# A change to a kernel

A Trainium2 kernel in raw Bass. Each change is traced through the code before it is run; then its result is given, and at the end why.

## The inputs

From the reference program:

~~~python
D_MODEL = 2048
BATCH = 1
SEQ = 1024
DEPTH = 1
DEC_BATCH = 8
DEC_SEQ = 16
PAST_LEN = 2048
CHUNK = 64
D_MIX = D_MODEL
D_GROUP = D_MIX // 4
ATT_HEADS = 8
ATT_DH = D_GROUP // ATT_HEADS
BAND = 8
REL_CLIP = 128
ML_HEADS = 4
ML_DH = D_GROUP // ML_HEADS
CONV_W = 3
S5_GROUP_CH = 16
S5_GROUPS = D_GROUP // S5_GROUP_CH
S5_STATE = 64
NORM_EPS = 1e-6
SPLITS = (D_GROUP,) * 4 + (D_GROUP,) * 5 + (2 * ML_HEADS,) + (D_GROUP,) * 4 + (D_GROUP,) * 2
D_IN = 15 * D_GROUP + 2 * ML_HEADS
kernel_name = "hybrid_streaming_encoder_step"
~~~

The reference program's inputs, by name, type and shape:

~~~text
x_prompt: float32 [1, 1024, 2048]
x_sample: float32 [8, 16, 2048]
cache_attn_k: float32 [1, 8, 512, 8, 64]
cache_attn_v: float32 [1, 8, 512, 8, 64]
state_mlstm_C: float32 [1, 8, 4, 128, 128]
state_mlstm_n: float32 [1, 8, 4, 128]
state_mlstm_m: float32 [1, 8, 4]
state_conv: float32 [1, 8, 2, 512]
state_s5_re: float32 [1, 8, 32, 64]
state_s5_im: float32 [1, 8, 32, 64]
norm_g: float32 [1, 2048]
w_in: float32 [1, 2048, 7688]
w_out: float32 [1, 2048, 2048]
attn_rel_bias: float32 [1, 8, 257]
mlstm_b_if: float32 [1, 8]
conv_w: float32 [1, 3, 512]
s5_A_re: float32 [1, 32, 64]
s5_A_im: float32 [1, 32, 64]
s5_log_dt: float32 [1, 32]
s5_B_re: float32 [1, 32, 64, 16]
s5_B_im: float32 [1, 32, 64, 16]
s5_C_re: float32 [1, 32, 16, 64]
s5_C_im: float32 [1, 32, 16, 64]
s5_D: float32 [1, 512]
s5_w_glu: float32 [1, 512, 512]
s5_b_glu: float32 [1, 512]
final_norm_g: float32 [2048]
~~~

## The kernel

This version passes the check below. Parts that the changes do not touch are left out, as marked.

~~~python
import concourse.bass as bass
from concourse import mybir
from contextlib import ExitStack
D = 2048
NP, NSTR, DT = 1024, 8, 16
NS = NSTR * DT
NT = NP + NS
TT = NT // 128
KT = D // 128
GC = NT // 3
BAND_KEYS = 640
SK = 512 + DT
LC = 8
NCP = NP // LC
NCS = NS // LC
NC = NCP + NCS
EPS = 1e-6
NEG = -1e30
TWO_PI = 6.283185307179586
PI_LO = 3.1415925
def T_SU(i, kind): return i
def T_ATT(i, kind): return 4 + 4 * i + kind
def T_MQ(i, kind): return 20 + i
def T_KV(i, kind): return 24 + 2 * i + kind
def T_S5(i, kind): return 32 + 3 * i + kind
def T_CE(i, kind): return 44 + 2 * i + kind
def T_CF(i, kind): return 52 + 2 * i + kind
NTILES = 60
def encoder_program(nc, x_all, w_in_t, w_gate, w_out_t, g_in, g_out, bias_p, bias_s, b_if, m_init,
# ... lines 30 to 33 left out
    F = mybir.dt.float32
    R = mybir.dt.float32r
    I32 = mybir.dt.int32
    ACT = mybir.ActivationFunctionType
    ALU = mybir.AluOpType
    AX = mybir.AxisListType.X
    ds = bass.ds
    def dram(name, shape):
        return nc.dram_tensor(name, shape, F, kind="Internal").ap()
# ... lines 43 to 47 left out
    with top:
        def sem(name):
            return top.enter_context(nc.semaphore(name))
        def sb(stack, name, shape, dt=F):
            return stack.enter_context(nc.sbuf_tensor(name, shape, dt))
# ... lines 53 to 79 left out
        PW = sb(top, "PW", [128, 2, LC + 1, 16])
        E1 = sb(top, "E1", [128, 2, 16])
        s5k = sb(top, "s5k", [128, 3, 16])
        G = top.enter_context(nc.psum_tensor("G", [128, 3, 512], F))
        X = top.enter_context(nc.psum_tensor("X", [128, 5, 512], F))
# ... lines 85 to 145 left out
        u4 = [sb(st4, f"u4{st}", [128, LC, NC]) for st in (0, 1, 3)]
        AC = sb(st4, "AC", [128, 2, 4, LC, 32])
        VT = sb(st4, "VT", [128, 2, LC, 128])
        T1 = VT[:, :, :, :].rearrange("p r t n -> p (r t n)")[:, 0:NT]
        Kt = sb(st4, "Kt", [128, 2, 4, 32])
        E5 = sb(st4, "E5", [128, 2, 4, NCP + 1])
        XS = sb(st4, "XS", [128, 2, 4, NC])
        u4.insert(2, XS[:, :, :, :].rearrange("p r s n -> p (r s) n"))
        wq = sb(st4, "wq", [128, 2, 4, 32])
        BC = sb(st4, "BC", [128, 2, 2, 4, 32])
# ... lines 156 to 158 left out
        SX = wqf[:, 0:128].rearrange("p (o r s n) -> p o r s n", o=2, r=2, s=4)
        FO = wqf[:, 128:200].rearrange("p (r s n) -> p r s n", r=2, s=4)
# ... lines 161 to 163 left out
        WT = sb(st5, "WT", [128, 4, 128])
# ... lines 165 to 175 left out
        EM = sb(st5m, "EM", [128, 4, 128])
        CT = sb(st5m, "CT", [128, 4, 129])
# ... lines 178 to 251 left out
        s5c = sem("s5c")
# ... lines 253 to 259 left out
        x5_mm = sem("x5_mm")
        u4_in = [sem(f"u4_in{st}") for st in range(4)]
        ca_done = sem("ca_done")
        xs_done = sem("xs_done")
        y5_mm = sem("y5_mm")
        t1_done = sem("t1_done")
# ... lines 266 to 310 left out
        kv_out = sem("kv_out")
        def gemm_segs(step, steps, tiles):
            cuts = steps if isinstance(steps, tuple) else [n * 6 * tiles // steps for n in range(steps + 1)]
            for s in range(cuts[step], cuts[step + 1]):
                yield s // 6, (s % 6) // 3, s % 3
        def tail_segs(a, b):
            for s in range(a, b):
                yield T_CF(0, 0) + s // 6, (s % 6) // 3, s % 3
        def glu_pieces(n):
            return (GLU_AT + n // 2, GLU_AT + n // 2 + n % 2)
        def band(g):
            return max(0, g - 4), min(g + 1, 5)
        def pslot(h, t):
            return (3 + h, 128 * t) if t < 4 else (2, 128 * h)
        def yslot(p):
            return (0, 1, 3, 2)[p]
        def outbank(c, a):
            return G[:, a] if c % 2 == 0 else X[:, a]
        class Chain:
            def __init__(self, eng, on, base=0):
                self.eng, self.on, self.base, self.count = eng, on, base, 0
            def __call__(self, ins):
                self.count += 1
                ins.then_inc(self.on, 1)
                self.eng.wait_ge(self.on, self.base + self.count)
        def rows_of_streams(a):
            return a[:, NP:NT].rearrange("p (b t) -> p b t", b=NSTR)
        def conv_in(eng, e, own, f):
            eng.wait_ge(cv_in, 48 * f + 64)
            own(e.tensor_tensor(cub[:, 2:], cv[:, 1, 0:NP], cv[:, 2, 0:NP], ALU.mult))
            own(e.tensor_tensor(cus[:, :, 2:], rows_of_streams(cv[:, 1]), rows_of_streams(cv[:, 2]), ALU.mult))
        def conv_taps(e, own, f):
            outs = (cy[:, 0:NP], rows_of_streams(cy))
            for j in range(3):
                for o, x in zip(outs, (cub[:, j:j + NP], cus[:, :, j:j + DT])):
                    if j == 0:
                        own(e.tensor_scalar(o, x, cw[:, 0, f:f + 1], None, ALU.mult))
                    else:
                        own(e.scalar_tensor_tensor(o, x, cw[:, j, f:f + 1], o, ALU.mult, ALU.add))
        def conv_z(eng, e, own, f):
            eng.wait_ge(cb_in, 32 * f + 32)
            own(e.tensor_tensor(cy, cy, cv[:, 3], ALU.mult))
        def conv_b(e, f):
            e.tensor_tensor(cy, cy, cv[:, 0], ALU.mult).then_inc(cv_done, 1)
        block = top.enter_context(nc.Block())
        @block.sync
        def _(sp):
            def load_w(T, kh):
                sp.wait_ge(w_split, 2 * T + kh + 1)
                sp.dma_start(wr[:, kh], w_in_t[T, :, 8 * kh:8 * kh + 8, :]).then_inc(wraw[kh], 16)
            def store_u(T, j):
                sp.wait_ge(evac_done, 3 * T + j + 4)
                if isinstance(T, int) and T <= T_SU(3, 0):
                    sp.dma_start(uT[T].rearrange("p (i n) -> p i n", i=LC)[:, :, GC // LC * j:GC // LC * (j + 1)],
                                 ev[:, j].rearrange("p (i n) -> p i n", i=LC)).then_inc(u_stored[j], 16)
                else:
                    sp.dma_start(uT[T, :, GC * j:GC * j + GC], ev[:, j]).then_inc(u_stored[j], 16)
            def gemm(T, kh, j, more=True):
                if j == 0 and more:
                    load_w(T + 1, kh)
                if kh == 1:
                    store_u(T, j)
            def stored(T):
                for j in range(3):
                    sp.wait_ge(u_stored[j], 16 * T + 32)
            def gemms(base, step, steps, tiles, last=False):
                for t, kh, j in gemm_segs(step, steps, tiles):
                    gemm(base + t, kh, j, not (last and t == tiles - 1))
            def load_x(t, s):
                sp.wait_ge(xt_mm, 4 * t + 4)
                sp.dma_start(xin[:, s], x_all[ds(t * 128, 128), :]).then_inc(x_in[s], 16)
# ... lines 382 to 409 left out
            def load_pair(i):
                sp.wait_ge(s_mm, 8 * i + 1)
                stored(4 + 4 * i + 1)
                sp.dma_start(aq[:, :], uT[4 + 4 * i, :, 0:NP]).then_inc(qk_in, 16)
                sp.dma_start(ak[:, :], uT[5 + 4 * i, :, 0:NP]).then_inc(qk_in, 16)
                sp.wait_ge(s_add, 8 * i + 1)
                sp.dma_start(abias[:, :, :], bias_p[ds(2 * i, 2)].rearrange("h p n -> p h n")).then_inc(ab_in, 16)
                stored(4 + 4 * i + 2)
                sp.dma_start(av[:, :], uT[6 + 4 * i, :, 0:NP]).then_inc(v_in, 16)
            def load_keys(b):
                sp.wait_ge(s_mm, 33)
                sp.wait_ge(kt_mm, 4 * b + 4)
                sp.dma_start(kc[:, :, :], k_cache[b].rearrange("(t p) n -> p t n", p=128)).then_inc(kc_in, 16)
# ... lines 423 to 436 left out
            sp.wait_ge(gt_dve, GATE_END)
            sp.wait_ge(s5c, S5_PREP)
            load_pair(0)
            gemms(5, 2, 3, 3)
# ... lines 441 to 450 left out
            for n, dst in enumerate((sq, sk, sv, sz)):
                for i in range(4):
                    sp.dma_start(dst[:, i], uT[T_ATT(i, n), :, NP:NT]).then_inc(ss_in, 16)
            sp.dma_start(sbias[:, :], bias_s).then_inc(ss_in, 16)
            def streams(i, last):
                for s in range(2):
                    b = 2 * i + s
                    sp.wait_ge(so_mm, 2 * b + 2)
                    sp.dma_start(vc[:, :, :], v_cache[b].rearrange("(t p) n -> p t n", p=128)).then_inc(vc_in, 16)
                    if not (last and s == 1):
                        load_keys(b + 1)
                    gemms(24 + 2 * i, s, 2, 2)
# ... lines 463 to 470 left out
            def load_u4(f, st):
                for g in range(4):
                    sp.dma_start(u4[st][32 * g:32 * g + 32, g:LC, :],
                                 uT[f, 32 * st:32 * st + 32].rearrange("p (i n) -> p i n", i=LC)[:, 0:LC - g, :]).then_inc(u4_in[st], 16)
            def load_bc(f):
                sp.dma_start(BC[:, 0], s5_b[:, :, ds(4 * f, 4), :]).then_inc(bc_in, 16)
                sp.dma_start(BC[:, 1], s5_c[:, :, ds(4 * f, 4), :]).then_inc(bc_in, 16)
            def load_s0(f):
                sp.dma_start(s0[:, :, :, :], s5_s0[:, :, ds(4 * f, 4), :]).then_inc(s5_in, 16)
                sp.dma_start(dD, s5_d[:, ds(4 * f, 4), :].rearrange("c s n -> c (s n)")).then_inc(s5_in, 16)
            def s5(f, last):
                sp.wait_ge(t1_done, 3 * f + 3)
                load_u4(f, 2)
                gemms(32 + 3 * f, 0, S5_CUTS[f], 3)
                gemms(32 + 3 * f, 1, S5_CUTS[f], 3)
                for n, (t, kh, j) in enumerate(gemm_segs(2, S5_CUTS[f], 3)):
# ... lines 487 to 492 left out
                    gemm(32 + 3 * f + t, kh, j)
                sp.wait_ge(xs_done, f + 2)
                sp.dma_start(s5_last[:, :, ds(4 * f, 4), :], FO).then_inc(g5_stored, 16)
                if not last:
                    load_s0(f + 1)
                sp.wait_ge(t1_done, 3 * f + 6)
                sp.dma_start(gS5[f], T1).then_inc(g5_stored, 16)
                gemms(32 + 3 * f, 3, S5_CUTS[f], 3)
            load_bc(0)
# ... lines 502 to 506 left out
            sp.wait_ge(g5_stored, 144)
            sp.wait_ge(y5_mm, 12)
            def load_chunk(c, s):
                sp.wait_ge(my_done, c + 1)
                for n, heads in enumerate((uT[20:24], uT[24:31:2], uT[25:32:2])):
                    sp.dma_start(mqkv[:, s, n], heads[:, :, ds(c * 128, 128)].rearrange("h p n -> p h n")).then_inc(mq_in[s], 16)
                sp.dma_start(bc[:, s].rearrange("p k h n -> p (k h) n"),
                             rows[:, :, ds(c * 128, 128)].rearrange("k h n -> (k h) n").unsqueeze(0).broadcast_to([128, 8, 128])).then_inc(mq_in[s], 16)
            def mlstm(i):
                for s in range(2):
                    c = 2 * i + s
                    sp.wait_ge(my_done, c + 2)
                    for n in range(2):
                        sp.dma_start(moz[:, n], uT[32 + n:42 + n:3, :, ds(c * 128, 128)].rearrange("h p n -> p h n")).then_inc(mo_in, 16)
                    load_chunk(c + 1, 1 - s)
                    for u in range(3):
                        gemms(44 + 2 * i, 3 * s + u, 6, 2)
                    sp.wait_ge(my_done, c + 3)
                    sp.dma_start(yT[4:8, :, ds(c * 128, 128)].rearrange("h p n -> p h n"), yb[:, :, :]).then_inc(my_stored, 16)
# ... lines 526 to 528 left out
            def pieces(a, b):
                for T, kh, j in tail_segs(a, b):
                    gemm(T, kh, j, T < NTILES - 1)
# ... lines 532 to 574 left out
            def load_conv(f):
                sp.dma_start(cv[:, 1], uT[T_CE(f, 0)]).then_inc(cv_in, 16)
                stored(T_CF(f, 0))
                sp.dma_start(cv[:, 2], uT[T_CF(f, 0)]).then_inc(cv_in, 16)
                sp.dma_start(cus[:, :, 0:2], conv_buf[f]).then_inc(cv_in, 16)
                sp.dma_start(cv[:, 3], uT[T_CE(f, 1)]).then_inc(cb_in, 16)
            def load_conv_b(f):
                stored(T_CF(f, 1))
                sp.dma_start(cv[:, 0], uT[T_CF(f, 1)]).then_inc(cb_in, 16)
            def store_conv(f):
                sp.wait_ge(cv_done, f + 1)
                sp.dma_start(yT[8 + f], cy).then_inc(cv_out, 16)
                sp.dma_start(conv_p[f], cub[:, NP:NP + 2]).then_inc(cv_out, 16)
                sp.dma_start(conv_s[f], cus[:, :, DT:DT + 2]).then_inc(cv_out, 16)
            def load_out_w(t, c, kh):
                for p in range(4 * kh, 4 * kh + 4):
                    sp.wait_ge(olo_done, 32 * t + 8 * c + p + 1)
                    sp.dma_start(orw[:, p % 4], w_out_t[c, :, 2 * p:2 * p + 2, :]).then_inc(ow_in[p % 4], 16)
            def load_y(t, p):
                sp.wait_ge(ylo_done, 4 * t + p + 1)
                sp.dma_start(yr[:, yslot(p)], yT[4 * p:4 * p + 4, :, t * GC:t * GC + GC].rearrange("k p n -> p k n")).then_inc(y_in[p], 16)
# ... lines 596 to 686 left out
        def _(pe):
            mm = nc.tensor.matmul
            tr = nc.tensor.transpose
            def gemm(T, kh, j, first=False):
# ... lines 691 to 704 left out
                elif j == 2:
                    last.then_inc(half0_mm, 1)
            def gemms(base, step, steps, tiles):
                for t, kh, j in gemm_segs(step, steps, tiles):
                    gemm(base + t, kh, j)
            pe.wait_ge(const_done, 13)
            def xpose(t, s):
                pe.wait_ge(xn_done, t + 1)
                for qd in range(4):
                    pe.wait_ge(h_done, 4 * t + qd + 1)
                    for k in range(4):
                        last = tr(X[:, qd, 128 * k:128 * k + 128],
                                  xin[:, s, 512 * qd + 128 * k:512 * qd + 128 * k + 128], ident[:, :])
                    last.then_inc(xt_mm, 1)
# ... lines 719 to 758 left out
            def attention(i, last_pair):
# ... lines 760 to 765 left out
                for g in range(8):
# ... lines 767 to 779 left out
                    for h in range(2):
                        for t in range(nk):
                            bk, c0 = pslot(h, t)
                            last = tr(X[:, bk, c0:c0 + 128], aS[:, g % 2, h, 128 * t:128 * t + 128], ident[:, :])
                    last.then_inc(tp_mm, 1)
                    for t, kh, j in tg[1:2]:
# ... lines 786 to 848 left out
            for f in range(4):
                gemms(32 + 3 * f, 0, S5_CUTS[f], 3)
                pe.wait_ge(sy_done, 9)
                pe.wait_ge(ab_done, f + 1)
                pe.wait_ge(t1_done, 3 * f + 3)
                for ri in range(2):
                    for hf in range(2):
                        for st in range(4):
                            last = tr(X[:, 2 * ri + hf, 128 * st:128 * st + 128],
                                      AC[:, ri, st, 4 - 4 * hf:8 - 4 * hf].rearrange("p t c -> p (t c)"), ident[:, :])
                        last.then_inc(vt5_mm, 1)
                for st in range(4):
                    for t in range(LC):
                        o = X[32 * (t % 4):32 * (t % 4) + 32, 4, 128 * (t // 4) + 32 * st:128 * (t // 4) + 32 * st + 32]
                        mm(o, AC[:, 0, st, t], BC[:, 1, 0, st], start=True, stop=False)
                        last = mm(o, AC[:, 1, st, t], BC[:, 1, 1, st], start=False, stop=True)
                last.then_inc(k5_mm, 1)
                gemms(32 + 3 * f, 1, S5_CUTS[f], 3)
                pe.wait_ge(vt5_ev, 4 * f + 4)
                pe.wait_ge(k5_ev, f + 1)
                for st in range(4):
                    pe.wait_ge(u4_in[st], 64 * f + 64)
                    for ri in range(2):
                        for hf in range(2):
                            for o, n in ((X[:, ri, 128 * st:128 * st + 128], slice(0, NCP)),
                                         (X[:, 4, XS5 + 64 * ri + 16 * st:XS5 + 64 * ri + 16 * st + NCS], slice(NCP, NC))):
                                last = mm(o, VT[:, ri, 4 * hf + st], u4[st][:, 3 + 4 * hf, n], start=(hf == 0), stop=(hf == 1))
                last.then_inc(x5_mm, 1)
                for bk, (i0, i1) in enumerate(Y5_BANKS):
                    for hf in range(2):
                        a = max(i0, 4 * hf)
                        if a < i1:
                            for st in range(4):
                                last = mm(X[32 * st:32 * st + 32, 2 + bk, NC * (a - i0):NC * (i1 - i0)], Kt[:, hf, st],
                                          u4[st][:, a - 4 * hf:i1 - 4 * hf, :].rearrange("p a n -> p (a n)"), start=(hf == 0), stop=False)
                last.then_inc(toep_mm, 1)
                gemms(32 + 3 * f, 2, S5_CUTS[f], 3)
                pe.wait_ge(ca_done, f + 2)
                pe.wait_ge(xs_done, f + 2)
                for bk, (i0, i1) in enumerate(Y5_BANKS):
                    for i in range(i0, i1):
                        for ri in range(2):
                            for st in range(4):
                                last = mm(X[32 * st:32 * st + 32, 2 + bk, NC * (i - i0):NC * (i - i0) + NC],
                                          AC[:, ri, st, i], XS[:, ri, st, :], start=False, stop=(i == i1 - 1 and ri == 1))
                    last.then_inc(y5_mm, 1)
                gemms(32 + 3 * f, 3, S5_CUTS[f], 3)
            def ml_front(qkv, waits):
                waits()
                for h in range(4):
                    last = tr(X[:, 3, 128 * h:128 * h + 128], qkv[2][:, h], ident[:, :])
                last.then_inc(vn_mm, 1)
                for h in range(4):
                    last = tr(X[:, 4, 128 * h:128 * h + 128], qkv[1][:, h], ident[:, :])
                last.then_inc(kn_mm, 1)
                for h in range(4):
                    last = mm(X[:, 0, 128 * h:128 * h + 128], qkv[1][:, h], qkv[0][:, h], start=True, stop=True)
                last.then_inc(st_mm, 1)
            with pe.Fori(0, 4) as i:
                for s in range(2):
                    c = 2 * i + s
                    def waits():
                        pe.wait_ge(t1_done, 15)
                        pe.wait_ge(mq_in[s], 64 * i + 64)
                        pe.wait_ge(ct_done, c + 1)
                        pe.wait_ge(hn_done, c + 1)
                        pe.wait_ge(my_done, c + 2)
# ... lines 916 to 935 left out
            def waits():
                pe.wait_ge(mq_in[0], 64 * 5)
                pe.wait_ge(ct_done, 9)
                pe.wait_ge(hn_done, 9)
                pe.wait_ge(my_done, 10)
            def pieces(a, b):
                for T, kh, j in tail_segs(a, b):
                    gemm(T, kh, j)
# ... lines 944 to 950 left out
            for h in range(4):
                pe.wait_ge(c_in[h % 2], 16 * (h // 2) + 16)
                if h:
                    pe.wait_ge(cu_done, h)
                for hf in range(2):
                    for b in range(4):
                        last = tr(X[:, hf, 128 * b:128 * b + 128], cnat[:, h % 2, 4 * hf + b], ident[:, :])
                    last.then_inc(ctt_mm, 1)
                pieces(HEAD_AT + 3 * h, HEAD_AT + 3 * h + 1)
# ... lines 960 to 962 left out
                for b in (0, 2, 4, 6, 1, 3, 5, 7):
                    pair = slice(32 * (b // 2), 32 * (b // 2) + 32)
                    mm(o[pair], qm[:, 128 * b + 32 * (b // 2):128 * b + 32 * (b // 2) + 32], ct8[:, b], start=(b % 2 == 0), stop=False)
                mm(o, WT[:, h], vn1[:, h], start=False, stop=True).then_inc(tp_done, 1)
                pe.wait_ge(wkm_done, h + 1)
                for hf in range(2):
                    last = mm(X[:, hf], vn1[:, h, 0:128],
                              wkm[:, 4 * hf:4 * hf + 4].rearrange("p b k -> p (b k)"), start=True, stop=True)
                last.then_inc(cu_mm, 1)
                if h:
# ... lines 973 to 1015 left out
        def _(act):
            fn = nc.scalar.activation
            def evac(T, kh, j, func, scale=1.0):
                if kh == 1:
                    act.wait_ge(bank_full, 3 * T + j + 4)
                    act.wait_ge(u_stored[j], 16 * T + 16)
                    fn(ev[:, j], G[:, j, 0:GC], func, scale=scale).then_inc(evac_done, 1)
            def evacs(base, step, steps, funcs):
                for t, kh, j in gemm_segs(step, steps, len(funcs)):
                    evac(base + t, kh, j, *funcs[t])
            COPY, SILU, SIGM = (ACT.Copy,), (ACT.Silu,), (ACT.Sigmoid,)
            def square(t):
                act.wait_ge(x_in[t % 4], 16 * (t // 4) + 16)
                fn(hlo[:, :, 128 * t:128 * t + 128], xin[:, t % 4].rearrange("p (k n) -> p k n", k=KT), ACT.Square,
                   accum_out=stat[:, 0, t:t + 1]).then_inc(sq_done, 1)
            def root(t):
                act.wait_ge(ms_done, t + 1)
                fn(stat[:, 2, t:t + 1], stat[:, 1, t:t + 1], ACT.Sqrt).then_inc(rms_done, 1)
            def high(t):
                for qd in range(4):
                    act.wait_ge(xt_mm, 4 * t + qd + 17)
                    fn(hhi[:, 4 * qd:4 * qd + 4, 128 * t:128 * t + 128], X[:, qd].rearrange("p (k n) -> p k n", k=4),
                       ACT.Copy).then_inc(hhi_done, 1)
# ... lines 1039 to 1047 left out
            def evac_su(T):
                for j in range(3):
                    act.wait_ge(bank_full, 3 * T + j + 4)
                    act.wait_ge(u_stored[j], 16 * T + 16)
                    fn(ev[:, j].rearrange("p (i n) -> p n i", i=LC), G[:, j, 0:GC].rearrange("p (n i) -> p n i", i=LC),
                       ACT.Copy).then_inc(evac_done, 1)
# ... lines 1054 to 1057 left out
            def evac_tile(T, func):
                for kh in range(2):
                    for j in range(3):
                        evac(T, kh, j, func)
# ... lines 1062 to 1085 left out
            def exps(i, g):
                n = 128 * band(g)[1]
                act.wait_ge(s_max, 8 * i + g + 1)
                for h in range(2):
                    last = fn(aS[:, g % 2, h, 0:n], aS[:, g % 2, h, 0:n], ACT.Exp, bias=ast[:, g % 2, h:h + 1],
                              accum_out=ast[:, g % 2, 2 + h:3 + h])
                last.then_inc(e_done, 1)
            def attention(i, last_pair):
                for src, dst in ((k_cache, k_shift), (v_cache, v_shift)):
                    act.dma_start(dst[ds(2 * i, 2)].rearrange("b r n -> r b n"),
                                  src[ds(2 * i, 2), DT:512, :].rearrange("b r n -> r b n")).then_inc(outs_done, 16)
                act.wait_ge(tp_mm, 9 * i + 2)
                fn(avn[:, :, :].rearrange("p a n -> p (a n)"), X[:, 3:5, :].rearrange("p a n -> p (a n)"), ACT.Copy).then_inc(tp_evac, 1)
                for g in range(8):
                    nk = band(g)[1]
                    T, kh = 8 + 4 * i + g // 2, g % 2
                    func = ACT.Silu if g // 2 == 3 and not last_pair else ACT.Copy
                    if g < 7:
                        exps(i, g + 1)
# ... lines 1105 to 1130 left out
                    fn(sS[:, :], sS[:, :], ACT.Exp, bias=sst[:, 0:1], accum_out=sst[:, 1:2]).then_inc(ss_e, 1)
                    act.wait_ge(pt_mm, b + 1)
                    fn(sPT[:, :], X[:, 2], ACT.Copy).then_inc(pt_ev, 1)
                    fn(sPN[:, :], X[0:DT, 3, 0:128], ACT.Copy).then_inc(pt_ev, 1)
                    scale = (128 ** -0.5, 1.0)[s]
                    evac(24 + 2 * i + s, 1, 0, ACT.Copy, scale)
                    act.wait_ge(so_mm, 2 * b + 4)
                    fn(sO, X[:, 4, 0:128], ACT.Copy).then_inc(pt_ev, 1)
                    evac(24 + 2 * i + s, 1, 1, ACT.Copy, scale)
                    evac(24 + 2 * i + s, 1, 2, ACT.Copy, scale)
            for f in range(4):
                evacs(32 + 3 * f, 0, S5_CUTS[f], [SIGM, SILU, SILU])
                for e in range(4):
                    act.wait_ge(vt5_mm, 4 * f + e + 1)
                    fn(VT[:, e // 2, 4 * (e % 2):4 * (e % 2) + 4].rearrange("p a n -> p (a n)"), X[:, e],
                       ACT.Copy).then_inc(vt5_ev, 1)
                evacs(32 + 3 * f, 1, S5_CUTS[f], [SIGM, SILU, SILU])
                evacs(32 + 3 * f, 2, S5_CUTS[f], [SIGM, SILU, SILU])
                for bk, (i0, i1) in enumerate(Y5_BANKS):
                    act.wait_ge(y5_mm, 3 * f + bk + 1)
                    fn(T1[:, NC * i0:NC * i1], X[:, 2 + bk, 0:NC * (i1 - i0)], ACT.Gelu_apprx_tanh).then_inc(t1_done, 1)
                evacs(32 + 3 * f, 3, S5_CUTS[f], [SIGM, SILU, SILU])
            with act.Fori(0, 4) as i:
                for s in range(2):
                    c = 2 * i + s
                    evacs(44 + 2 * i, 3 * s, 6, [COPY, SILU])
                    act.wait_ge(vn_mm, c + 1)
                    fn(vn1[:, :, 0:128], X[:, 3].rearrange("p (h n) -> p h n", h=4), ACT.Copy).then_inc(vn_done, 1)
                    act.wait_ge(d_done, c + 1)
                    fn(EM[:, :, :], EM[:, :, :], ACT.Exp).then_inc(em_done, 1)
                    for u in (1, 2):
                        evacs(44 + 2 * i, 3 * s + u, 6, [COPY, SILU])
            def pieces(a, b):
                for T, kh, j in tail_segs(a, b):
                    evac(T, kh, j, ACT.Copy)
            pieces(0, 1)
            act.wait_ge(vn_mm, 9)
            fn(vn1[:, :, 0:128], X[:, 3].rearrange("p (h n) -> p h n", h=4), ACT.Copy).then_inc(vn_done, 1)
            act.wait_ge(d_done, 9)
# ... lines 1170 to 1172 left out
            for h in range(4):
                if h:
                    act.wait_ge(tp_done, h)
                for hf in range(2):
                    act.wait_ge(ctt_mm, 2 * h + hf + 1)
                    fn(ct8[:, 4 * hf:4 * hf + 4, 0:128], X[:, hf].rearrange("p (b n) -> p b n", b=4),
                       ACT.Copy).then_inc(ctt_ev, 1)
                pieces(HEAD_AT + 3 * h, HEAD_AT + 3 * h + 3)
# ... lines 1181 to 1189 left out
            def high_y(t, kh):
                for p in (2 * kh, 2 * kh + 1):
                    act.wait_ge(y_in[p], 16 * t + 16)
                    if p < 2:
                        act.wait_ge(ou_mm, 4 * t + 1)
                    else:
                        act.wait_ge(ob_mm, 12 * t + 1)
                    fn(yhi[:, 4 * p:4 * p + 4], yr[:, yslot(p)], ACT.Copy).then_inc(yhi_done, 1)
            def high_w(t, c, kh):
                for p in range(4 * kh, 4 * kh + 4):
                    act.wait_ge(ow_in[p % 4], 16 * (8 * t + 2 * c + kh) + 16)
                    if kh == 0:
                        act.wait_ge(ou_mm, 4 * t + c + 1)
                    else:
                        act.wait_ge(ob_mm, 12 * t + 3 * c + 1)
                    fn(ohi[:, kh, 2 * (p % 4):2 * (p % 4) + 2], orw[:, p % 4], ACT.Copy).then_inc(ohi_done, 1)
            def high(t, c):
                for kh in range(2):
                    if c == 0:
                        high_y(t, kh)
                    high_w(t, c, kh)
# ... lines 1211 to 1229 left out
        def _(dve):
            v = nc.vector
            tt, stt, tsc, cp = v.tensor_tensor, v.scalar_tensor_tensor, v.tensor_scalar, v.tensor_copy
            MUL, ADD, SUB, MAX, MIN = ALU.mult, ALU.add, ALU.subtract, ALU.max, ALU.min
            dve.wait_ge(g_loaded, 16)
            def mean(t):
                dve.wait_ge(sq_done, t + 1)
                tsc(stat[:, 1, t:t + 1], stat[:, 0, t:t + 1], 1.0 / D, EPS, MUL, ADD).then_inc(ms_done, 1)
            def rstd(t):
                dve.wait_ge(rms_done, t + 1)
                v.reciprocal(stat[:, 3, t:t + 1], stat[:, 2, t:t + 1]).then_inc(rstd_done, 1)
            def norm(t):
                dve.wait_ge(rstd_done, t + 1)
                stt(xin[:, t % 4], xin[:, t % 4], stat[:, 3, t:t + 1], gb[:, :], MUL, MUL).then_inc(xn_done, 1)
            def low(t):
                for qd in range(4):
                    dve.wait_ge(hhi_done, 4 * t + qd + 1)
                    sl = (slice(None), slice(4 * qd, 4 * qd + 4), slice(128 * t, 128 * t + 128))
                    tt(hlo[sl], X[:, qd].rearrange("p (k n) -> p k n", k=4), hhi[sl].bitcast(F), SUB).then_inc(h_done, 1)
            for t in range(2):
# ... lines 1250 to 1294 left out
            def per_chunk(out, a, small):
                for sl, n, so in ((slice(0, NP), 128, slice(0, 8)), (slice(NP, NT), DT, slice(8, 16))):
                    g(tt(out[:, sl].rearrange("p (c n) -> p c n", n=n), a[:, sl].rearrange("p (c n) -> p c n", n=n),
                         small[:, so].unsqueeze(2).broadcast_to([4, 8, n]), ADD))
# ... lines 1299 to 1308 left out
            C3 = TWO_PI - C1 - C2
            def reduce_angle(dst, src, whole):
                c5(tsc(smi[:, :], src, 1.0 / TWO_PI, None, MUL))
                c5(cp(whole, smi[:, :]))
                c5(stt(dst, whole, -C1, src, MUL, ADD))
                c5(stt(dst, whole, -C2, dst, MUL, ADD))
                c5(stt(dst, whole, -C3, dst, MUL, ADD))
                c5(tsc(dst, dst, -PI_LO, PI_LO, MAX, MIN))
            def quarter_turn(dst, src):
                c5(tsc(dst, src, -1.0, None, MUL))
                c5(tt(dst, dst, src, MAX))
                return tsc(dst, dst, -1.0, TWO_PI / 4, MUL, ADD)
# ... lines 1321 to 1380 left out
            def normalise(i, g):
                n = 128 * band(g)[1]
                dve.wait_ge(e_done, 8 * i + g + 1)
                v.reciprocal(ast[:, g % 2, 4:6], ast[:, g % 2, 2:4]).then_inc(r_done, 1)
                dve.wait_ge(r_done, 8 * i + g + 1)
                for h in range(2):
                    last = tsc(aS[:, g % 2, h, 0:n], aS[:, g % 2, h, 0:n], ast[:, g % 2, 4 + h:5 + h], None, MUL)
                last.then_inc(p_done, 1)
            def attention(i, last_pair):
                for g in range(8):
# ... lines 1391 to 1399 left out
                    dve.wait_ge(o_mm, 8 * i + g + 1)
                    qs = slice(128 * g, 128 * g + 128)
                    tt(az[:, qs], X[:, 4, 0:128], az[:, qs], MUL).then_inc(y_done, 1)
            add_max(0, 0)
# ... lines 1404 to 1433 left out
            for st in (0, 1, 3):
                for g in range(1, 4):
                    last = v.memset(u4[st][32 * g:32 * g + 32, 0:g, :], 0.0)
            last.then_inc(zero_done, 1)
            dve.wait_ge(zero_done, 2)
            Va = VT[:, 0].rearrange("p (a b) n -> p a b n", a=2)
            Vb = VT[:, 1].rearrange("p (a b) n -> p a b n", a=2)
            We = VT[:, 1, 4:8].rearrange("p (r a) (b n) -> p r (a b) n", r=2, b=2)
            with dve.Fori(0, 4) as f:
                c5 = Chain(dve, s5c, S5_PREP + f * S5_STEPS)
                st4s = ds(4 * f, 4)
                dve.wait_ge(bc_in, 32 * f + 32)
                c5(tsc(BC[:, 1, 1], BC[:, 1, 1], -1.0, None, MUL))
                Bb = [VT[:, 1, 1 + n].rearrange("p (s c) -> p s c", s=4) for n in range(2)]
                w = VT[:, 1, 3].rearrange("p (s c) -> p s c", s=4)
                co_re, co_im = (s5k[:, n, st4s].unsqueeze(2).broadcast_to([128, 4, 32]) for n in (1, 2))
                c5(tt(Bb[0], BC[:, 0, 0], co_re, MUL))
# ... lines 1451 to 1458 left out
                m = 1
                while m < NCP:
                    a, b = slice(1, m + 1), slice(m + 1, 2 * m + 1)
                    mul = [E5[:, n:n + 1, :, m:m + 1].broadcast_to([128, 2, 4, m]) for n in range(2)]
                    w = We[:, :, :, 0:m]
# ... lines 1464 to 1467 left out
                    m *= 2
                dve.wait_ge(t1_done, 3 * f + 3)
                dve.wait_ge(g5_stored, 32 * f + 16)
                for g in range(1, 4):
                    v.memset(u4[2][32 * g:32 * g + 32, 0:g, :], 0.0)
                ACv = [AC[:, n].rearrange("p s t c -> p t s c") for n in range(2)]
                full = [128, LC, 4, 32]
                pw = [[PW[:, n, o:o + LC, st4s].unsqueeze(3).broadcast_to(full) for n in range(2)] for o in range(2)]
                Bx = [x.unsqueeze(1).broadcast_to(full) for x in Bb]
                w = VT[:, 0].rearrange("p t (s c) -> p t s c", s=4)
                c5(tt(ACv[0], pw[0][0], Bx[0], MUL))
                c5(tt(w, pw[0][1], Bx[1], MUL))
# ... lines 1480 to 1484 left out
                dve.wait_ge(k5_mm, f + 1)
                c5(cp(Kt[:, :, :, :].rearrange("p h s c -> p (h s c)"), X[:, 4, 0:256]))
                dve.wait_ge(s5_in, 32 * f + 48)
                tt(Kt[0:32, 0].rearrange("p s c -> p (s c)"), X[0:32, 4, 0:128], dD, ADD).then_inc(k5_ev, 1)
                dve.wait_ge(k5_ev, f + 1)
                Cx = [BC[:, 1, n] for n in range(2)]
                def add_product(out, m, op):
                    for t in range(0, LC, 2):
                        im = PW[:, 1, 1 + t:3 + t, st4s].unsqueeze(3).broadcast_to([128, 2, 4, 32])
                        c5(tt(wq[:, :, :, :], im, Cx[m].unsqueeze(1).broadcast_to([128, 2, 4, 32]), MUL))
                        last = tt(out[:, t:t + 2], out[:, t:t + 2], wq[:, :, :, :], op)
                        if t < LC - 2:
                            c5(last)
                    return last
                c5(tt(ACv[0], pw[1][0], Cx[0].unsqueeze(1).broadcast_to(full), MUL))
                c5(tt(ACv[1], pw[1][0], Cx[1].unsqueeze(1).broadcast_to(full), MUL))
                c5(add_product(ACv[0], 1, ADD))
                add_product(ACv[1], 0, SUB).then_inc(ca_done, 1)
                dve.wait_ge(ca_done, f + 2)
                dve.wait_ge(x5_mm, f + 1)
                Xp = X[:, 0:2, :].rearrange("p r (s n) -> p r s n", s=4)
                Xs = X[:, 4, XS5:XS5 + 128].rearrange("p (r s n) -> p r s n", r=2, s=4)
                Ex = [E5[:, n:n + 1, :, 0:NCP].broadcast_to([128, 2, 4, NCP]) for n in range(2)]
                c5(tt(Va, Xp, Ex[0], MUL))
                c5(tt(Vb, Xp, Ex[1], MUL))
                c5(tt(Va[:, 0], Va[:, 0], Vb[:, 1], SUB))
                c5(tt(Va[:, 1], Va[:, 1], Vb[:, 0], ADD))
                for n in range(2):
                    for st in range(4):
                        r8 = s5k[:, 0, ds(4 * f + st, 1)]
                        c5(v.tensor_tensor_scan(Vb[:, n, st], r8.broadcast_to([128, NCP]), Va[:, n, st], 0.0, MUL, ADD))
                dve.wait_ge(toep_mm, f + 1)
                after = XS[:, :, :, 1:NCP + 1]
                c5(v.memset(XS[:, :, :, 0:1], 0.0))
                c5(tt(after, Vb, Ex[0], MUL))
                c5(tt(Va, Vb, Ex[1], MUL))
                c5(tt(after[:, 0], after[:, 0], Va[:, 1], ADD))
                c5(tt(after[:, 1], after[:, 1], Va[:, 0], SUB))
                c5(cp(FO[:, :, :, 8], XS[:, :, :, NCP]))
                A8 = [PW[:, n:n + 1, LC, st4s].unsqueeze(3).broadcast_to([128, 2, 4, 8]) for n in range(2)]
                c5(cp(XS[:, :, :, NCP:NC:2], s0[:, :, :, :]))
                for step in range(2):
                    src = XS[:, :, :, NCP + step:NC:2]
                    c5(tt(SX[:, 0], src, A8[0], MUL))
                    c5(tt(SX[:, 1], src, A8[1], MUL))
                    c5(tt(SX[:, 0, 0], SX[:, 0, 0], SX[:, 1, 1], SUB))
                    c5(tt(SX[:, 0, 1], SX[:, 0, 1], SX[:, 1, 0], ADD))
                    if step == 0:
                        c5(tt(XS[:, :, :, NCP + 1:NC:2], SX[:, 0], Xs[:, :, :, 0:NCS:2], ADD))
                    else:
                        tt(FO[:, :, :, 0:8], SX[:, 0], Xs[:, :, :, 1:NCS:2], ADD).then_inc(xs_done, 1)
                assert c5.count == S5_STEPS, c5.count
            dve.wait_ge(g5_stored, 144)
            for z in (v.memset(CT[:, :, :], 0.0), v.memset(vn1[:, :, 128:129], 1.0)):
                z.then_inc(zero_done, 1)
            dve.wait_ge(zero_done, 4)
            def ml_gates(c, s, mask):
                for h in range(4):
                    last = stt(EM[:, h], bc[:, s, 0, h], col[:, ds(c, 1), 2, h], mask[:, :], ADD, ADD)
                last.then_inc(d_done, 1)
                tt(q2[:, :, :], mqkv[:, s, 0], bc[:, s, 1], MUL).then_inc(q2_done, 1)
            def ml_mid(c, k_scaled, wt_out, em):
                dve.wait_ge(kn_mm, c + 1)
                kx = X[:, 4].rearrange("p (h n) -> p h n", h=4)
                k_scaled(kx).then_inc(wk_done, 1)
                dve.wait_ge(em_done, c + 1)
                dve.wait_ge(st_mm, c + 1)
                tt(wt_out, em, X[:, 0].rearrange("p (h n) -> p h n", h=4), MUL).then_inc(wt_done, 1)
            def ml_norm(c, d2, h_out):
                P = X[:, 2:4, 0:258].rearrange("p a (h n) -> p a h n", h=2)
                den = d2[:, 0].rearrange("p (a h) -> p a h", a=2)
                inv = d2[:, 1].rearrange("p (a h) -> p a h", a=2)
                floor = col[:, ds(c, 1), 0].rearrange("p o (a h) -> p (o a) h", a=2)
                k = Chain(dve, den_c, 4 * c)
                k(tsc(den, P[:, :, :, 128], -1.0, None, MUL))
                k(tt(den, P[:, :, :, 128], den, MAX))
                k(tt(den, den, floor, MAX))
                k(v.reciprocal(inv, den))
                tt(h_out.rearrange("p (a h) n -> p a h n", a=2), P[:, :, :, 0:128],
                   inv.unsqueeze(3).broadcast_to([128, 2, 2, 128]), MUL).then_inc(hn_done, 1)
# ... lines 1565 to 1597 left out
            def spread_head(h):
                if h:
                    dve.wait_ge(cn_mm, h)
                    dve.wait_ge(tp_done, h)
                cp(ct8[:, :, 128], nin[:, h]).then_inc(ctt_ev, 1)
                cp(qm[:, :].rearrange("p (b n) -> p b n", b=NSTR)[:, :, 0:DT],
                   q2[:, h].rearrange("p (b n) -> p b n", b=NSTR)).then_inc(qm_done, 1)
                tt(wkm[:, :, :], wsk[:, h:h + 1].broadcast_to([128, NSTR, 128]),
                   wsm[:, h].unsqueeze(2).broadcast_to([128, NSTR, 128]), MUL).then_inc(wkm_done, 1)
            for h in range(4):
# ... lines 1608 to 1613 left out
                dve.wait_ge(cu_mm, h + 1)
                for hf in range(2):
                    cs = cnat[:, s, 4 * hf:4 * hf + 4].rearrange("p b k -> p (b k)")
                    last = tt(cs, cs, X[:, hf], ADD)
                last.then_inc(cu_done, 1)
                dve.wait_ge(cn_mm, h + 1)
# ... lines 1620 to 1626 left out
            def glu(f):
                z = gsz[:, f % 2]
                dve.wait_ge(sg_done, 3 * f + 6)
                tt(gsg[:, :], gsg[:, :], gl[:, f], MUL).then_inc(gm_done, 1)
                dve.wait_ge(gm_done, f + 1)
                dve.wait_ge(gz_in[f % 2], 16 * (f // 2) + 16)
                zn = z.rearrange("p (n i) -> p n i", i=LC)
                tt(zn, zn, gsg[:, :].rearrange("p (i n) -> p n i", i=LC), MUL).then_inc(gy_done, 1)
# ... lines 1635 to 1646 left out
            def low_y(t, kh):
                for p in (2 * kh, 2 * kh + 1):
                    dve.wait_ge(yhi_done, 4 * t + p + 1)
                    tt(ylo[:, 4 * p:4 * p + 4], yr[:, yslot(p)], yhi[:, 4 * p:4 * p + 4].bitcast(F), SUB).then_inc(ylo_done, 1)
            def low_w(t, c, kh):
                for p in range(4 * kh, 4 * kh + 4):
                    dve.wait_ge(ohi_done, 32 * t + 8 * c + p + 1)
                    sl = (slice(None), kh, slice(2 * (p % 4), 2 * (p % 4) + 2))
                    tt(olo[sl], orw[:, p % 4], ohi[sl].bitcast(F), SUB).then_inc(olo_done, 1)
            def low(t, c):
                for kh in range(2):
                    if c == 0:
                        low_y(t, kh)
                    low_w(t, c, kh)
# ... lines 1661 to 1667 left out
            for t in range(3):
                for c in range(4):
# ... lines 1670 to 1674 left out
                    for a in range(3):
                        dve.wait_ge(ob_mm, 12 * t + 3 * c + a + 2)
                        cs = slice(512 * c, 512 * c + 512)
                        tt(xo[:, a, cs], outbank(c, a), xo[:, a, cs], ADD).then_inc(xa_done, 1)
                dve.wait_ge(oq_done, 12 * t + 12)
                v.reduce_sum(fst[:, :, 4], fst[:, :, 0:4], AX).then_inc(ms_done, 1)
                dve.wait_ge(ms_done, TT + 2 * t + 1)
                tsc(fst[:, :, 5], fst[:, :, 4], 1.0 / D, EPS, MUL, ADD).then_inc(ms_done, 1)
                dve.wait_ge(rms_done, TT + t + 1)
                v.reciprocal(fst[:, :, 7], fst[:, :, 6]).then_inc(rstd_done, 1)
                dve.wait_ge(rstd_done, TT + t + 1)
                dve.wait_ge(f_stored, 48 * t + 16)
                for a in range(3):
                    stt(fo[:, a], xo[:, a], fst[:, a, 7:8], go[:, :], MUL, MUL).then_inc(f_done, 1)
HEAD_AT, TURN_AT, GLU_AT, CONV_AT, LAST = 3, 15, 22, 28, 48
GATE_ABS, GATE_ROWS, GATE_ARGS, GATE_DSEL, GATE_END = 6, 26, 32, 33, 37
GATE_WINT, GATE_R = 6, 8
S5_CUTS = ((0, 8, 10, 18, 18), (0, 4, 6, 15, 18), (0, 4, 6, 15, 18), (0, 4, 6, 15, 18))
S5_PREP, S5_STEPS = 56, 89
Y5_BANKS = ((0, 3), (3, 6), (6, 8))
XS5 = 288
_OUTS = [("y_all", (NT, D)), ("kv_new", (4, 2, 128, 640)), ("k_shift", (NSTR, 512 - DT, 512)),
         ("v_shift", (NSTR, 512 - DT, 512)), ("c_prompt", (4, 128, 128)), ("n_prompt", (128, 4)),
         ("m_last", (4, 16)), ("c_stream", (4, 128, NSTR, 128)), ("n_stream", (128, 4, NSTR)),
         ("conv_p", (4, 128, 2)), ("conv_s", (4, 128, NSTR, 2)), ("s5_last", (128, 2, 16, 9))]
def kernel(**inputs):
    import numpy as np
    import concourse.bacc as bacc
    from concourse.bass_utils import run_bass_kernel_spmd
    a = {k: np.asarray(v) for k, v in inputs.items()}
    x_all = np.concatenate([a["x_prompt"][0], a["x_sample"].reshape(NS, D)], axis=0)
    w = a["w_in"][0].reshape(KT, 128, -1)
    start = {"aq": 0, "ak": 512, "av": 1024, "az": 1536, "mq": 2048, "mk": 2560, "mv": 3072, "mo": 3584, "mz": 4096,
             "cb": 4616, "cc": 5128, "cx": 5640, "cz": 6152, "su": 6664, "sz": 7176}
    w_in_t = np.zeros((NTILES, 128, KT, 128), np.float32)
    w_gate = w[:, :, 4608:4616].transpose(1, 0, 2)
    for names, tile in ((("su",), T_SU), (("aq", "ak", "av", "az"), T_ATT), (("mq",), T_MQ), (("mk", "mv"), T_KV),
                        (("mo", "mz", "sz"), T_S5), (("cc", "cz"), T_CE), (("cx", "cb"), T_CF)):
        for kind, n in enumerate(names):
            for i in range(4):
                c0 = start[n] + 128 * i
                w_in_t[tile(i, kind)] = w[:, :, c0:c0 + 128].transpose(1, 0, 2)
    w_out_t = a["w_out"][0].reshape(KT, 128, 4, 512).transpose(2, 1, 0, 3)
    rb = a["attn_rel_bias"][0]
# ... lines 1719 to 1724 left out
    def states(x):
        return x.reshape((16, 2, 64) + x.shape[2:]).transpose((1, 2, 0) + tuple(range(3, x.ndim + 1))).reshape((128, 16) + x.shape[2:])
    def spread(x):
        x = x.reshape(16, 2, 64, 16)
        out = np.zeros((2, 64, 16, 32), np.float32)
        out[0, :, :, 0:16] = x[:, 0].transpose(1, 0, 2)
        out[1, :, :, 16:32] = x[:, 1].transpose(1, 0, 2)
        return out.reshape(128, 16, 32)
    def spread_d(x):
        out = np.zeros((32, 16, 32), np.float32)
        out[np.arange(32), :, np.arange(32)] = x.reshape(16, 32).T
        return out
# ... lines 1737 to 1755 left out
    args = [nc.dram_tensor(k, v.shape, mybir.dt.from_np(v.dtype), kind="ExternalInput").ap() for k, v in arrays.items()]
    args += [nc.dram_tensor(k, s, mybir.dt.float32, kind="ExternalOutput").ap() for k, s in _OUTS]
# ... lines 1758 to 1761 left out
    caches = [np.concatenate([r[n].reshape(NSTR, 512 - DT, 8, 64), kv[i, 512:].reshape(NSTR, DT, 8, 64)], axis=1)[None]
              for i, n in enumerate(("k_shift", "v_shift"))]
    s5 = s5.reshape(2, 64, 2, 16, 9).transpose(2, 4, 3, 0, 1).reshape(2, 9, 32, 64)
    return (y[None, :NP], y[NP:].reshape(NSTR, DT, D),
# ... lines 1766 to 1774 left out
~~~

## The check

Each version is built for the chip and then run in the instruction-level simulator with its race detector on. The run must end, and the outputs must be finite and agree with the reference within bounds. A version can fail by a data race, a semaphore race, a deadlock, NaN or inf, wrong values, a read of memory that it has not written, or a refusal by the build. The simulator fills memory that was never written with NaN and refuses most reads of bytes that still belong to an earlier tile.

## Change 1, to the kernel above

~~~diff
--- before.py
+++ after.py
@@ -868,28 +868,32 @@
                 pe.wait_ge(k5_ev, f + 1)
                 for st in range(4):
                     pe.wait_ge(u4_in[st], 64 * f + 64)
-                    for ri in range(2):
+                    for ri in range(2 if st < 3 else 1):
                         for hf in range(2):
-                            for o, n in ((X[:, ri, 128 * st:128 * st + 128], slice(0, NCP)),
-                                         (X[:, 4, XS5 + 64 * ri + 16 * st:XS5 + 64 * ri + 16 * st + NCS], slice(NCP, NC))):
-                                last = mm(o, VT[:, ri, 4 * hf + st], u4[st][:, 3 + 4 * hf, n], start=(hf == 0), stop=(hf == 1))
+                            mm(X[:, ri, NC * st:NC * st + NC] if st < 3 else X[:, 2, 0:NC], VT[:, ri, 4 * hf + st], u4[st][:, 3 + 4 * hf, :],
+                               start=(hf == 0), stop=(hf == 1))
+                for half in range(2):
+                    n = slice(64 * half, 64 + 80 * half)
+                    for hf in range(2):
+                        last = mm(X[:, half, 3 * NC:3 * NC + n.stop - n.start], VT[:, 1, 4 * hf + 3], u4[3][:, 3 + 4 * hf, n],
+                                  start=(hf == 0), stop=(hf == 1))
                 last.then_inc(x5_mm, 1)
-                for bk, (i0, i1) in enumerate(Y5_BANKS):
+                for bk, c0, i0, i1 in Y5_BANKS:
                     for hf in range(2):
                         a = max(i0, 4 * hf)
                         if a < i1:
                             for st in range(4):
-                                last = mm(X[32 * st:32 * st + 32, 2 + bk, NC * (a - i0):NC * (i1 - i0)], Kt[:, hf, st],
+                                last = mm(X[32 * st:32 * st + 32, bk, c0 + NC * (a - i0):c0 + NC * (i1 - i0)], Kt[:, hf, st],
                                           u4[st][:, a - 4 * hf:i1 - 4 * hf, :].rearrange("p a n -> p (a n)"), start=(hf == 0), stop=False)
                 last.then_inc(toep_mm, 1)
                 gemms(32 + 3 * f, 2, S5_CUTS[f], 3)
                 pe.wait_ge(ca_done, f + 2)
                 pe.wait_ge(xs_done, f + 2)
-                for bk, (i0, i1) in enumerate(Y5_BANKS):
+                for bk, c0, i0, i1 in Y5_BANKS:
                     for i in range(i0, i1):
                         for ri in range(2):
                             for st in range(4):
-                                last = mm(X[32 * st:32 * st + 32, 2 + bk, NC * (i - i0):NC * (i - i0) + NC],
+                                last = mm(X[32 * st:32 * st + 32, bk, c0 + NC * (i - i0):c0 + NC * (i - i0) + NC],
                                           AC[:, ri, st, i], XS[:, ri, st, :], start=False, stop=(i == i1 - 1 and ri == 1))
                     last.then_inc(y5_mm, 1)
                 gemms(32 + 3 * f, 3, S5_CUTS[f], 3)
@@ -1146,9 +1150,9 @@
                        ACT.Copy).then_inc(vt5_ev, 1)
                 evacs(32 + 3 * f, 1, S5_CUTS[f], [SIGM, SILU, SILU])
                 evacs(32 + 3 * f, 2, S5_CUTS[f], [SIGM, SILU, SILU])
-                for bk, (i0, i1) in enumerate(Y5_BANKS):
-                    act.wait_ge(y5_mm, 3 * f + bk + 1)
-                    fn(T1[:, NC * i0:NC * i1], X[:, 2 + bk, 0:NC * (i1 - i0)], ACT.Gelu_apprx_tanh).then_inc(t1_done, 1)
+                for bk, c0, i0, i1 in Y5_BANKS:
+                    act.wait_ge(y5_mm, 3 * f + bk - 1)
+                    fn(T1[:, NC * i0:NC * i1], X[:, bk, c0:c0 + NC * (i1 - i0)], ACT.Gelu_apprx_tanh).then_inc(t1_done, 1)
                 evacs(32 + 3 * f, 3, S5_CUTS[f], [SIGM, SILU, SILU])
             with act.Fori(0, 4) as i:
                 for s in range(2):
@@ -1502,11 +1506,14 @@
                 add_product(ACv[1], 0, SUB).then_inc(ca_done, 1)
                 dve.wait_ge(ca_done, f + 2)
                 dve.wait_ge(x5_mm, f + 1)
-                Xp = X[:, 0:2, :].rearrange("p r (s n) -> p r s n", s=4)
-                Xs = X[:, 4, XS5:XS5 + 128].rearrange("p (r s n) -> p r s n", r=2, s=4)
+                X5 = X[:, 0:2, 0:3 * NC].rearrange("p r (s n) -> p r s n", s=3)
                 Ex = [E5[:, n:n + 1, :, 0:NCP].broadcast_to([128, 2, 4, NCP]) for n in range(2)]
-                c5(tt(Va, Xp, Ex[0], MUL))
-                c5(tt(Vb, Xp, Ex[1], MUL))
+                for V, e in ((Va, Ex[0]), (Vb, Ex[1])):
+                    c5(tt(V[:, :, 0:3], X5[:, :, :, 0:NCP], e[:, :, 0:3], MUL))
+                    c5(tt(V[:, 0, 3], X[:, 2, 0:NCP], e[:, 0, 3], MUL))
+                    for half in range(2):
+                        n = slice(64 * half, 64 * half + 64)
+                        c5(tt(V[:, 1, 3, n], X[:, half, 3 * NC:3 * NC + 64], e[:, 1, 3, n], MUL))
                 c5(tt(Va[:, 0], Va[:, 0], Vb[:, 1], SUB))
                 c5(tt(Va[:, 1], Va[:, 1], Vb[:, 0], ADD))
                 for n in range(2):
@@ -1529,10 +1536,13 @@
                     c5(tt(SX[:, 1], src, A8[1], MUL))
                     c5(tt(SX[:, 0, 0], SX[:, 0, 0], SX[:, 1, 1], SUB))
                     c5(tt(SX[:, 0, 1], SX[:, 0, 1], SX[:, 1, 0], ADD))
+                    dst = XS[:, :, :, NCP + 1:NC:2] if step == 0 else FO[:, :, :, 0:8]
+                    c5(tt(dst[:, 0, 3], SX[:, 0, 0, 3], X[:, 2, NCP + step:NC:2], ADD))
+                    c5(tt(dst[:, 1, 3], SX[:, 0, 1, 3], X[:, 1, 3 * NC + 64 + step:3 * NC + 80:2], ADD))
+                    last = tt(dst[:, :, 0:3], SX[:, 0, :, 0:3], X5[:, :, :, NCP + step:NC:2], ADD)
                     if step == 0:
-                        c5(tt(XS[:, :, :, NCP + 1:NC:2], SX[:, 0], Xs[:, :, :, 0:NCS:2], ADD))
-                    else:
-                        tt(FO[:, :, :, 0:8], SX[:, 0], Xs[:, :, :, 1:NCS:2], ADD).then_inc(xs_done, 1)
+                        c5(last)
+                last.then_inc(xs_done, 1)
                 assert c5.count == S5_STEPS, c5.count
             dve.wait_ge(g5_stored, 144)
             for z in (v.memset(CT[:, :, :], 0.0), v.memset(vn1[:, :, 128:129], 1.0)):
@@ -1690,9 +1700,8 @@
 GATE_ABS, GATE_ROWS, GATE_ARGS, GATE_DSEL, GATE_END = 6, 26, 32, 33, 37
 GATE_WINT, GATE_R = 6, 8
 S5_CUTS = ((0, 8, 10, 18, 18), (0, 4, 6, 15, 18), (0, 4, 6, 15, 18), (0, 4, 6, 15, 18))
-S5_PREP, S5_STEPS = 56, 89
-Y5_BANKS = ((0, 3), (3, 6), (6, 8))
-XS5 = 288
+S5_PREP, S5_STEPS = 56, 99
+Y5_BANKS = ((2, 144, 0, 2), (3, 0, 2, 5), (4, 0, 5, 8))
 _OUTS = [("y_all", (NT, D)), ("kv_new", (4, 2, 128, 640)), ("k_shift", (NSTR, 512 - DT, 512)),
          ("v_shift", (NSTR, 512 - DT, 512)), ("c_prompt", (4, 128, 128)), ("n_prompt", (128, 4)),
          ("m_last", (4, 16)), ("c_stream", (4, 128, NSTR, 128)), ("n_stream", (128, 4, NSTR)),
~~~

### Trace

1. The hunks in order.
- PE state matmuls: (st<3, ri) now write X[:, ri, 144*st:144*st+144]; (st=3, ri=0) writes X[:, 2, 0:144]; (st=3, ri=1) is split over banks 0 and 1 at column 432. x5_mm is unchanged.
- PE Toeplitz and y5 matmuls: bank and column offset come from the new Y5_BANKS; toep_mm and y5_mm are unchanged.
- ACT Gelu: reads X[:, bk, c0:...], waits y5_mm >= 3f+bk-1.
- DVE products: Va and Vb are built from X5 (banks 0, 1), X[:, 2, 0:128] and the halves at column 432.
- DVE stream steps: three adds per step, reading banks 2, 1 and 0:2; xs_done moves after the loop.
- Constants: S5_STEPS 89 to 99, new Y5_BANKS, XS5 removed.

2. Shapes. NCP = 128, NCS = 16, NC = 144. Banks 0 and 1 hold 3*144 = 432 columns of st 0..2. Half 0 has n = 0:64, output 432:496; half 1 has n = 64:144, 80 columns, output 432:512. Both fit 512. Bank 2 holds 0:144 plus Y5 (2, 144, 0, 2) at 144:432. Banks 3 and 4 hold 432 columns each. No output crosses a bank.

3. Accumulation groups of the state matmuls. Do two groups stand open in one bank? The loop is now st, ri, hf with a single output inside, so each start=True is followed at once by its start=False partner onto the same columns. A later start=True in the same bank clears bits of finished groups only. The Trainium skill, "PSUM — Partial Sum Buffer", states that such a start clears bits, not data, so finished sums stay readable. The groups are sound.

4. Toeplitz groups, run by hand.
- Bank 2 (i 0..2): hf=0, a=0, output 144:432, rhs u4[:, 0:2], start=True per quadrant st. hf=1: a=4, not below 2, skipped. This clears the bits of columns 0:144, but nothing accumulates there afterwards.
- Bank 3 (i 2..5): hf=0, a=2, output 0:432, rhs u4[:, 2:5]. hf=1, a=4, output 288:432, rhs u4[:, 0:1], accumulating.
- Bank 4 (i 5..8): hf=0, a=5, output 0:432, rhs 5:8. hf=1, a=5, rhs 1:4, accumulating.
The y5 matmuls add at c0+144*(i-i0), all columns written by the hf=0 start, and no start=True hits banks 2..4 in the printed lines between. Position i gets u4[i] and, for i >= 4, u4[i-4], as before.

5. Semaphore counts. The old products took 2 chain steps, the new 2*(1+1+2) = 8, so +6. The old stream adds took one chained step; the new take 2+1 in step 0 and 2 in step 1, total 5, so +4. 89+10 = 99 matches S5_STEPS. xs_done still rises once per f, on the step 1 add. The two earlier adds into FO were waited on by c5, so the store of FO sees them. ACT: bk = 2, 3, 4 gives 3f+1, 3f+2, 3f+3; f=0 gives 1..3, f=3 gives 10..12, equal to the old values. T1 ranges 0:288, 288:720, 720:1152 cover NT.

6. DVE indices. Va is [p, 2, 4, 128]; V[:, :, 0:3] is [2, 3, 128] against X5[..., 0:128]. V[:, 1, 3, n] half 1 reads bank 1, 432:496, which holds chunks 64:128. Stream chunks 128:144 of (ri=1, st=3) lie at bank 1, 496:512, and the read `3 * NC + 64 + step:3 * NC + 80:2` is 496+step:512:2, eight elements. X[:, 2, 128+step:144:2] is eight elements as well. Every instruction has one PSUM input and an SBUF output. All read bytes are written by the state matmuls before `dve.wait_ge(x5_mm, f + 1)`.

7. PE writes against earlier readers. Bank 2 columns 0:144 were last read by the ACT copy e=2; `pe.wait_ge(vt5_ev, 4 * f + 4)` closes that. Toeplitz bank 4 now writes 0:432 over the K region 0:256; `pe.wait_ge(k5_ev, f + 1)` follows both DVE reads of it. The next f's transposes into banks 0..3 wait t1_done >= 3f+3 for that f, behind y5_mm and xs_done, so the DVE reads are finished.

8. DVE reading bank 2 while PE writes bank 2. PE runs `last.then_inc(x5_mm, 1)` and then, with no wait in between, the Toeplitz matmuls. The first of them, entry (2, 144, 0, 2), write X[32*st:32*st+32, 2, 144:432] for st 0..3, so all four quadrants. DVE passes `dve.wait_ge(x5_mm, f + 1)`, runs one product on banks 0 and 1, and then `tt(V[:, 0, 3], X[:, 2, 0:NCP], e[:, 0, 3], MUL)` on all 128 partitions of bank 2.
Does anything order that read against those writes? DVE's last waits before it, the chain's own on s5c apart, are ca_done (its own) and x5_mm, which fires before the Toeplitz matmuls. `dve.wait_ge(toep_mm, f + 1)` stands only after the scans. PE waits for nothing from DVE until ca_done and xs_done, after toep_mm. In the old code the products at this point read banks 0 and 1 only, while Toeplitz wrote 2..4, and the bank 4 read Xs came after the toep_mm wait. The columns are disjoint, 0:128 against 144:432. The Trainium skill, "PSUM — Partial Sum Buffer", states that two engines on the same bank and quadrant collide even at different addresses, and colliding reads return wrong data. The pair is unordered from f=0, for Va and again for Vb.
On timing, the four bank 2 matmuls come first and DVE may still be in add_product, so a physical overlap is possible rather than certain. The missing order holds on every schedule. This is a PSUM bank conflict.

9. Remaining places. The stream adds read banks 0, 1 and 2 after the toep_mm wait and before xs_done, which PE waits for ahead of the y5 matmuls into bank 2, so those are ordered on both sides. The ACT Gelu of bank 2 runs after y5_mm while PE writes bank 3, a different bank, and DVE's reads ended before xs_done. The interleaved gemms evacuate from G, not X; the body of gemm is left out. No SBUF or PSUM allocation grows.

10. Weighing. Shapes, counts, written-bits and values trace correctly, so a build refusal, a deadlock and an unwritten read find no support. The one fault is step 8: the DVE read of X[:, 2, 0:128] has no order against the Toeplitz writes into X[:, 2, 144:432], first met at f=0. The bytes do not overlap, so a pass remains possible if only byte overlap or actual simultaneity is flagged. The forecast is a data race as a PSUM bank conflict on bank 2.

Verdict before the run: it fails with a data race (chance of passing: 22 in 100).

### Result

The version failed with a data race.

~~~text
PsumBankConflict: PSUM bank conflict (core 0): DVE READ(X) and the earlier PE WRITE(X) both use PSUM bank 5, partitions 0-31, and nothing orders them: the earlier instruction is PE instruction #6246 and engine DVE is only synchronized with PE instructions through #6245.
Prior Instruction I-5788 :  PE Matmult out=[dt.float32@X_set+1168:[[2560, 32], [1, 288]]] in=[dt.float32@u40_set:[[1152, 128], [1, 288]], dt.float32@Kt_set:[[256, 128], [1, 32]]] start_tensor_calc=True stop_tensor_calc=False tile_size=(128, 32) tile_position=(0, 0) 
Current Instruction I-12901 : DVE TensorTensor wait:S[s5c]>=R[DVE_tmp_12898] out=[dt.float32@VT_set+384:[[2048, 128], [1, 128]]] in=[dt.float32@X_set+1024:[[2560, 128], [1, 128]], dt.float32@E5_set+387:[[1032, 128], [1, 128]]] op=AluOpType.mult  update:S[s5c]++1
~~~

## Trying a fix

Step 8 found it: bank 5 is `X[:, 2]`; PE writes from 1168 = 1024 + 144, DVE reads from 1024. DVE is synchronized through #6245, one short of #6246. Moving the `toep_mm` wait ahead of both products orders them and adds no semaphore.

~~~diff
--- before.py
+++ after.py
@@ -1509,4 +1509,5 @@
                 X5 = X[:, 0:2, 0:3 * NC].rearrange("p r (s n) -> p r s n", s=3)
                 Ex = [E5[:, n:n + 1, :, 0:NCP].broadcast_to([128, 2, 4, NCP]) for n in range(2)]
+                dve.wait_ge(toep_mm, f + 1)
                 for V, e in ((Va, Ex[0]), (Vb, Ex[1])):
                     c5(tt(V[:, :, 0:3], X5[:, :, :, 0:NCP], e[:, :, 0:3], MUL))
@@ -1521,5 +1522,4 @@
                         r8 = s5k[:, 0, ds(4 * f + st, 1)]
                         c5(v.tensor_tensor_scan(Vb[:, n, st], r8.broadcast_to([128, NCP]), Va[:, n, st], 0.0, MUL, ADD))
-                dve.wait_ge(toep_mm, f + 1)
                 after = XS[:, :, :, 1:NCP + 1]
                 c5(v.memset(XS[:, :, :, 0:1], 0.0))
~~~

The wait now precedes both reads of bank 2, and PE holds back its next writes there until `xs_done`. Toeplitz needs nothing that DVE does after `x5_mm`, so no wait cycle arises. `XS`, which shares bytes with `u4[2]`, is still written after `toep_mm`. No count changes; 99 stays. The start flags clear bits of columns 0:144, not their data. What remains is a wrong value or a left-out line, so a pass is strongly favoured. Chance of passing: 91 in 100.

The patched version passed the check.

The run confirms the forecast; the patched version was not run on a chip. It cures the fault, but with more order than needed: the first product reads only X[:, 0:2], and the wait also covers the writes to X[:, 3] and X[:, 4]. That gives up the overlap of those products with the Toeplitz matmuls. The same wait placed ahead of the first read of X[:, 2] would spare the first product.

## Why change 1 failed

The deciding rule, from the Trainium skill, "PSUM — Partial Sum Buffer", as step 8 cites it, is that two engines need an order per bank and quadrant, whatever the columns. Before the change the products read X[:, 0:2], apart from the Toeplitz banks, and Xs was read after the toep_mm wait.

On a chip, an overlap in time would raise PSUM_COLLISION and could corrupt the read (not run).

The trace in hindsight. The trace's forecast was right, and step 8 decided it. The result settles the doubt in step 10: a missing order on a shared bank is flagged without byte overlap. The patched version keeps the 99 steps, Y5_BANKS and all indices, and its pass supports steps 2 to 6. Steps 4 and 9 rested on the left-out body of gemm staying out of X. Step 7 rested on a starting count of 3 for t1_done, which the printed waits imply but no printed line sets. The try's claim that PE holds back its next writes to X[:, 2] until xs_done, like step 9, rests on that body of gemm and on a starting count of 1 for xs_done, which no printed line sets either.

To carry over. When PSUM outputs are repacked so that two results share a bank, check that every two accesses by different engines to the same bank and quadrant, reads and writes alike, are ordered by semaphores in one direction or the other, even where the columns are disjoint. For a read, the matmuls issued before it must be covered by a semaphore that it waits on, and the later ones must wait for the read.
